# A change to a kernel

A Trainium2 kernel in raw Bass. Each change is traced through the code before it is run; then its result is given, and at the end why.

## The inputs

From the reference program:

~~~python
D_MODEL = 1024
BATCH = 1
SEQ = 512
DEPTH = 1
DEC_BATCH = 8
DEC_SEQ = 8
PAST_LEN = 4096
PAGE_SIZE = 128
CHUNK = 128
A_GROUPS = 4
A_WIDTH = 1024
A_GDIM = A_WIDTH // A_GROUPS
DN_HEADS = 8
DN_KDIM = 128
DN_VDIM = 128
DN_QK = DN_HEADS * DN_KDIM
DN_V = DN_HEADS * DN_VDIM
DN_CONV_CH = 2 * DN_QK + DN_V
CONV_W = 4
DN_CHUNK = 64
N_GROUPS = 4
EXP_PER_GROUP = 8
N_EXPERTS = N_GROUPS * EXP_PER_GROUP
TOP_K = 2
D_EXPERT = 256
N_MOD = 6
EPS = 1e-6
IN_SIZES = (A_WIDTH, A_WIDTH, DN_CONV_CH, DN_V, DN_HEADS, DN_HEADS, D_MODEL, D_MODEL)
IN_WIDTH = A_WIDTH * 2 + DN_CONV_CH + DN_V + DN_HEADS * 2 + D_MODEL * 2
kernel_name = 'hybrid_gmlp_gdn_hmoe_step'
~~~

The reference program's inputs, by name, type and shape:

~~~text
x_prompt: float32 [1, 512, 1024]
x_sample: float32 [8, 8, 1024]
c_prompt: float32 [1, 1024]
c_sample: float32 [8, 1024]
state_conv: float32 [1, 8, 3, 3072]
state_delta: float32 [1, 8, 8, 128, 128]
w_ada: float32 [1, 1024, 6144]
b_ada: float32 [1, 6144]
norm1: float32 [1, 1024]
norm2: float32 [1, 1024]
w_in: float32 [1, 1024, 8208]
conv_w: float32 [1, 4, 3072]
a_log: float32 [1, 8]
dt_bias: float32 [1, 8]
dn_norm: float32 [1, 128]
ln_v_w: float32 [1, 1024]
ln_v_b: float32 [1, 1024]
w_s: float32 [1, 4, 128, 128]
b_s: float32 [1, 4, 128]
w_pa: float32 [1, 1024, 1024]
w_pb: float32 [1, 1024, 1024]
w_o: float32 [1, 1024, 1024]
w_rg: float32 [1, 1024, 4]
b_rg: float32 [1, 4]
w_re: float32 [1, 1024, 32]
b_re: float32 [1, 32]
w_e_gate: float32 [1, 4, 8, 1024, 256]
w_e_up: float32 [1, 4, 8, 1024, 256]
w_e_down: float32 [1, 4, 8, 256, 1024]
final_norm: float32 [1024]
~~~

## The kernel

This version passes the check below. Parts that the changes do not touch are left out, as marked.

~~~python
import math
import numpy as np
import concourse.bass as bass
from concourse import mybir
from contextlib import ExitStack, contextmanager
F32 = mybir.dt.float32
BF16 = mybir.dt.bfloat16
I32 = mybir.dt.int32
U32 = mybir.dt.uint32
U16 = mybir.dt.uint16
ALU = mybir.AluOpType
ACT = mybir.ActivationFunctionType
AX = mybir.AxisListType
D = 1024
KC = D // 128
SEQ = 512
# ... lines 17 to 19 left out
NT = 5
ROWS = [128] * 4 + [NB * NS]
H = 8
EPS = 1e-6
NG, NE, KTOP, DE = 4, 32, 2, 256
GW = 512
# ... lines 26 to 29 left out
def tile_cols(t):
    return slice(128 * t, 128 * t + ROWS[t])
# ... lines 32 to 36 left out
class Stream:
# ... lines 38 to 42 left out
        def add(name, w, col, width=GW):
# ... lines 44 to 52 left out
        for gate, col, w in (("ga", 6160, ins["w_pa"][0]), ("gb", 7184, ins["w_pb"][0])):
# ... lines 54 to 57 left out
    def load(self, sp, n, free=None):
# ... lines 59 to 64 left out
    def load_chunks(self, sp, n, lo, hi, arrived):
        src, width = self.src[n]
        sp.dma_start(self.ring[:, n % 2, lo:hi, 0:width], src[:, lo:hi]).then_inc(arrived, 16)
# ... lines 68 to 75 left out
    def sem(name):
        mine.append(nc.alloc_semaphore(name=name))
        return mine[-1]
# ... lines 79 to 83 left out
    sb = lambda name, shape, dt=F32: ctx.enter_context(nc.sbuf_tensor(name, shape, dt))
    m.ident = sb("ident", [128, 128])
    m.ones = sb("ones", [128, 1])
# ... lines 87 to 101 left out
    def keep(ap, pattern, base, mult, op=ALU.is_ge, fill=0.0):
# ... lines 103 to 116 left out
def phase_front(nc, m, ins, outs, st, psum):
    with ExitStack() as ctx:
        sb = lambda name, shape, dt=F32: ctx.enter_context(nc.sbuf_tensor(name, shape, dt))
        sem = ctx.enter_context(semaphores(nc))
# ... lines 121 to 131 left out
        xt = sb("xt", [128, NT, D])
        T = nc.alloc_sbuf_tensor_at("zu_T", [128, 4, 4, HALF], F32, offset=xt_at)
        sq = sb("x_sq", [128, D])
        ss = sb("x_ss", [128, NT])
        rs = sb("x_rs", [128, NT])
# ... lines 137 to 149 left out
        S = nc.alloc_sbuf_tensor_at("zu_S", [128, 2, 4, 128], F32, offset=srow_at)
# ... lines 151 to 175 left out
        with nc.Block() as block:
# ... lines 177 to 204 left out
            def _(pool):
# ... lines 206 to 213 left out
                g.memset(ss[:, :], 1.0).then_inc(init, 1)
# ... lines 215 to 217 left out
                for t in range(NT):
                    pool.wait_ge(xsq, t + 1)
                    q = rs[:, t:t + 1]
                    g.tensor_scalar(q, ss[:, t:t + 1], 1.0 / D, EPS, ALU.mult, ALU.add).then_inc(xstep, 1)
# ... lines 222 to 237 left out
            def _(act):
# ... lines 239 to 241 left out
                for t in range(4):
                    act.dma_start(xt[:, t, :], ins["x_prompt"][0, tile_cols(t), :]).then_inc(xloaded[t], 16)
                act.dma_start(xt[0:64, 4, :], ins["x_sample"].rearrange("b s d -> (b s) d")).then_inc(xloaded[4], 16)
# ... lines 245 to 250 left out
                for t in range(NT):
# ... lines 252 to 254 left out
                    a.activation(sq[0:ROWS[t], :], xt[0:ROWS[t], t, :], ACT.Square, accum_out=ss[0:ROWS[t], t:t + 1]).then_inc(xsq, 1)
                    if t == 0:
                        act.wait_ge(init, 2)
                        for q in range(4):
                            act.dma_start(bada[32 * q:32 * q + 9, 0:4].rearrange("p (h k) c -> p h (k c)", h=2),
                                          ins["b_ada"][0, D * (q // 2):D * (q // 2) + D].rearrange("(h x n) -> x h n", h=2, x=2)[q % 2].partition_broadcast(9)).then_inc(bloaded, 16)
                def modulate(h):
# ... lines 262 to 264 left out
                    for c in range(4 * h + 1, 4 * h + 4, 2):
                        a.activation(m.hT[:, c, 0:SEQ], m.hT[:, c, 0:SEQ], ACT.Identity, bias=shift1[:, c, 0:1], scale=scale1[:, c, 0:1]).then_inc(hod, 1)
                modulate(0)
                for q in range(4):
                    act.dma_start(bada[32 * q:32 * q + 9, 4:12], ins["b_ada"][0].rearrange("(j q c) -> q j c", q=4, c=128)[q, 4:12].partition_broadcast(9)).then_inc(brest, 16)
                act.dma_start(srow[:, :], ins["state_conv"][0].rearrange("b j c -> (b j) c")).then_inc(sload, 16)
                modulate(1)
                for i, (j, t) in enumerate(ZV_ORDER):
# ... lines 273 to 280 left out
                    if i == 2:
                        act.dma_start(lnw[:, :], ins["ln_v_w"][0].partition_broadcast(128)).then_inc(pload, 16)
                        act.dma_start(lnb[:, :], ins["ln_v_b"][0].partition_broadcast(128)).then_inc(pload, 16)
                        act.dma_start(bsr[:, :, :], ins["b_s"][0].partition_broadcast(128)).then_inc(pload, 16)
# ... lines 285 to 289 left out
                for i in range(PAIRS):
                    c = PLAIN + 2 * i
                    act.wait_ge(zmm, 7 * i + 1)
                    a.copy(m.aT[:, c, early], zu_bank(i, 0)).then_inc(p1d, 1)
# ... lines 294 to 448 left out
            def _(dve):
# ... lines 450 to 457 left out
                def scale_x(t):
                    dve.wait_ge(xrs, t + 1)
                    v.tensor_scalar(xt[0:ROWS[t], t, :], xt[0:ROWS[t], t, :], rs[0:ROWS[t], t:t + 1], None, ALU.mult).then_inc(xsc, 1)
# ... lines 461 to 479 left out
                def modulate(h):
# ... lines 481 to 493 left out
                    for c in range(4 * h, 4 * h + 4, 2):
                        v.tensor_scalar(m.hT[:, c, 0:SEQ], m.hT[:, c, 0:SEQ], scale1[:, c, 0:1], shift1[:, c, 0:1], ALU.mult, ALU.add).then_inc(hev, 1)
# ... lines 496 to 606 left out
    for hf in range(2):
# ... lines 608 to 625 left out
def phase_mid(nc, m, ins, outs, st, psum):
    with ExitStack() as ctx:
        sem = ctx.enter_context(semaphores(nc))
        two = lambda name: [sem(f"{name}_{g}") for g in range(2)]
        base, zz_base = m.mid_base, m.zz_base
        def at(name, shape, offset, dt=F32, start=None):
# ... lines 632 to 642 left out
        LB, XT, pr = at("L_blocks", [128, 32, 32], 40960), at("X_blocks", [128, 32, 32], 45056), at("products", [128, 1024], 49152)
# ... lines 644 to 660 left out
        S = at("S", [128, H, 128], 0, start=ring1)
        r = at("r", [128, H, 128], 4096, start=ring1)
        w = at("w", [128, H, 128], 8192, start=ring1)
        sq = at("o_sq", [128, H, 128], 12288, start=ring1)
# ... lines 665 to 692 left out
        sqd, msd, fstep, fod, ond, otr, zd = two("o_sq"), two("ms_done"), sem("fo_step"), two("fo_done"), two("on_done"), two("o_tr"), two("gated")
# ... lines 694 to 705 left out
        earlier = lambda n: stage(n)[:, HIST:HIST + HALF]
# ... lines 707 to 711 left out
        bank = lambda b: psum[:, b, :].rearrange("p (h c) -> p h c", h=4)
# ... lines 713 to 752 left out
        with nc.Block() as block:
            @block.sync
            def _(sp):
# ... lines 756 to 758 left out
                sp.dma_start(dtb[:, :], ins["dt_bias"][0].partition_broadcast(128)).then_inc(dpl, 16)
                sp.dma_start(alog[:, :], ins["a_log"][0].partition_broadcast(128)).then_inc(dpl, 16)
# ... lines 761 to 764 left out
                sp.dma_start(LT[:, :, :], m.gc_dram[0:32, :].partition_broadcast(128)).then_inc(gcb, 16)
                sp.dma_start(LT4[:, :, :], m.gc_dram[32:40, 0:64].partition_broadcast(64)).then_inc(gcb, 16)
# ... lines 767 to 782 left out
                sp.dma_start(m.t_dram, pr[:, :].rearrange("p (i c) -> p i c", c=32)).then_inc(xout, 16)
# ... lines 784 to 818 left out
            def _(pool):
                p = nc.gpsimd
                p.memset(wba[:, :, :], 0.0).then_inc(init, 1)
                p.memset(m.ss[:, :, :], 1.0).then_inc(init, 1)
# ... lines 823 to 907 left out
            def _(act):
                a = nc.scalar
                def evacuate(n):
# ... lines 911 to 917 left out
                    a.copy(newz(n)[:, :, HIST:], psum[:, b + 1, SEQ - HALF:HALF].rearrange("p (b s) -> p b s", s=NS)).then_inc(zev, 1)
                def apply_silu(n):
                    act.wait_ge(conv, n + 1)
                    a.activation(qkvT[:, CH[n], 0:SEQ], y[:, n % 2, 0:SEQ], ACT.Silu)
                    a.activation(qkvT[:, CH[n], SEQ:TOK].rearrange("p (b s) -> p b s", s=NS), newy(n), ACT.Silu).then_inc(silu, 1)
                def square(n):
# ... lines 924 to 929 left out
                    a.activation(sqn[:, :], psum[0:64, 5, 0:128], ACT.Square, accum_out=m.ss[0:64, 4, CH[n]:CH[n] + 1]).then_inc(qsq, 1)
                def stage_p1(i):
# ... lines 932 to 935 left out
                    a.copy(earlier(n), psum[:, 7 * i % 4, 0:HALF]).then_inc(p1d, 1)
# ... lines 937 to 950 left out
                def prepare(n):
                    if n == 1:
                        act.wait_ge(bamm, 1)
                        a.copy(baT[:, 0:HALF], psum[:, 6, 0:HALF])
                        a.copy(baT[:, HALF:TOK], psum[:, 7, 0:HALF]).then_inc(baev, 1)
# ... lines 956 to 1016 left out
                def keep_last(i):
# ... lines 1018 to 1020 left out
                    a.copy(cout[:, i % 2, :], psum[0:27, 6 + i % 2, :]).then_inc(cev, 1)
# ... lines 1022 to 1067 left out
                def keep_w(t):
                    for g in G2:
# ... lines 1070 to 1073 left out
                        a.copy(w_of(t)[0:ROWS[t], hs(g)], bank(2 + g)[0:ROWS[t]]).then_inc(wcp[g], 1)
# ... lines 1075 to 1113 left out
            def _(pe):
# ... lines 1115 to 1408 left out
                for hh in range(H):
# ... lines 1410 to 1428 left out
                    if 1 <= hh < 6 or hh == 7:
                        n, hf = (3, 1) if hh == 7 else ((hh + 1) // 2, (hh + 1) % 2)
# ... lines 1431 to 1436 left out
            def _(dve):
# ... lines 1438 to 1573 left out
                v.tensor_copy(pr[:, :].rearrange("p (i c) -> p i c", c=32), XT[:, :, :].rearrange("p c i -> p i c")).then_inc(subd, 1)
# ... lines 1575 to 1611 left out
                def gate(t):
# ... lines 1613 to 1688 left out
OVER_BLOCKS = 18
LONE = NE // 2
LONE_AT = 8
FIXED = NE // 2 + 1
STEPS = (NE + OVER_BLOCKS) // 2
LAST = FIXED - 1
# ... lines 1695 to 1704 left out
def block_pair(s):
    if s > LONE or s < LONE_AT:
        return s
    return LONE if s == LONE_AT else s - 1
class Region:
    def __init__(self, nc, offset):
        self.nc, self.offset = nc, offset
    def __call__(self, name, shape, dt=F32):
        x = self.nc.alloc_sbuf_tensor_at(name, shape, dt, offset=self.offset)
        size = 2 if dt == BF16 else 4
        for n in shape[1:]:
            size *= n
        self.offset += -(-size // 32) * 32
        return x
# ... lines 1719 to 1721 left out
    rows = lambda name, offset: nc.alloc_sbuf_tensor_at(name, [128, 2, 2, D], F32, offset=offset)
    m.spare = (ring + 49152, ring + 83968)
# ... lines 1724 to 1735 left out
class Routing:
    def __init__(self, nc, m, sem):
# ... lines 1738 to 1740 left out
        self.mv, self.both = small("mv", [128, 2, NT]), small("both", [128, NT, NE], BF16)
# ... lines 1742 to 1745 left out
        self.ones, self.const = keep("ones_row", [128, 128]), keep("logit_const", [128, 36])
# ... lines 1747 to 1760 left out
        self.table_done, self.weight_logits = sem("table_done"), sem("r_weight_logits")
# ... lines 1762 to 1765 left out
def choose_experts(nc, dve, m, r, lo, hi, part):
    v = nc.vector
    n = hi - lo
    at = slice(lo, hi)
# ... lines 1770 to 1795 left out
def split_pairs(nc, dve, m, r, lo, hi):
    v = nc.vector
    at, shape = slice(lo, hi), [128, 2, hi - lo, NE // 2]
    one = r.one[:, :, at, :].rearrange("p k t (s u) -> p k t s u", u=2)
    for k in range(2):
        last = v.tensor_tensor(r.onehot_step[:, k, at, :], one[:, k, :, :, 0], one[:, k, :, :, 1], ALU.add)
    last.then_inc(r.split, 1)
    dve.wait_ge(r.split, 1 if lo == 0 else 2)
    for x, part in enumerate((r.high, r.low)):
        for k in range(2):
            last = v.tensor_tensor(r.parts[:, x, k, at, :], r.onehot_step[:, k, at, :],
                                   part[:, k, at].unsqueeze(2).broadcast_to([128, hi - lo, NE // 2]), ALU.mult)
def slot_rows_of(nc, dve, m, r, lo, hi, counts):
    v = nc.vector
    at, n = slice(lo, hi), hi - lo
# ... lines 1811 to 1814 left out
    dve.wait_ge(r.counted, 1 if lo == 0 else 2)
# ... lines 1816 to 1823 left out
    for k in range(2):
        for p in range(lo, hi):
            last = v.tensor_scalar(r.onehot_slot[:, k, p, :], m.slots[:, :], r.v[:, k, p:p + 1], None, ALU.is_equal)
    last.then_inc(r.hot, 1)
def load_x(eng, ins, m, p):
    if ORDER[p] == 4:
        return eng.dma_start(m.x2[p][0:64, :], ins["x_sample"].rearrange("b s d -> (b s) d"))
    return eng.dma_start(m.x2[p][:, :], ins["x_prompt"][0, tile_cols(ORDER[p]), :])
def merge_programs(nc, m, ins, st, psum, sem):
    sb = lambda offset, name, shape, dt=F32: Region(nc, m.merge_base + offset)(name, shape, dt)
# ... lines 1834 to 1838 left out
    ss, rstd = sb(96256, "x2_ss", [128, NT + 1]), sb(96288, "x2_rstd", [128, NT])
    wr = Region(nc, m.spare[0])("w_router", [128, KC, 36])
    S = sb(51200, "S_weights", [128, 2, 3, 4, 128])
    Th = sb(63488, "T_h", [128, 3, 4, HALF])
# ... lines 1843 to 1848 stand in the diff
    modn = sb(51200, "mod_new", [128, 3, D])
    h2T = Region(nc, m.spare[1])("h2T", [128, KC, 128])
    xld, mld, nld, rld = sem("x2_loaded"), sem("mod_loaded"), sem("mod_new_loaded"), sem("router_loaded")
    gev, mev, init = sem("gate_ev"), sem("m_ev"), sem("m_init")
    prod, win, sd, td, hd = sem("pair_mm"), sem("pair_sum"), sem("S_done"), sem("T_done"), sem("T_h_done")
    p1d = sem("p1_kept")
    omm, oev, x2d, sc2 = sem("o_mm"), sem("o_ev"), sem("x2_done"), sem("sc2_done")
# ... lines 1856 to 1868 left out
    gate = lambda i: tile_of(i) % 2 == 0
    gev_after = lambda i: 4 + 2 * sum(gate(k) for k in range(i + 1))
    mev_after = lambda i: sum((0 if gate(k) else 2 if tile_of(k) < 4 else 4) for k in range(i + 1))
    mixer = lambda q: m.aT if q < 4 else m.zzT
    half = token_half
    n0, n1 = (lambda j: slice(128 * j, 128 * j + 128)), (lambda j: slice(256 + 128 * j, 384 + 128 * j))
    def sync(sp):
# ... lines 1876 to 1887 left out
        for p, t in enumerate(ORDER[:END]):
            sp.wait_ge(x2d, 2 * p + 2)
            sp.dma_start(m.x2_dram[tile_cols(t), :], m.x2[p][0:ROWS[t], :]).then_inc(x2st if p < EARLY_POS else x2st_late, 16)
            if p == 1:
                sp.wait_ge(h2d, 2)
                for late in range(EARLY_POS, NT):
                    load_x(sp, ins, m, late).then_inc(xlate[late - EARLY_POS], 16)
            if p == EARLY_POS - 1:
                sp.wait_ge(h2d, EARLY_POS)
                sp.wait_ge(x2st, 16 * EARLY_POS)
# ... lines 1898 to 1903 stand in the diff
        sp.wait_ge(h2st[0], 48)
        sp.wait_ge(h2st[1], 32)
        load_down(sp, m, ins, 1, (2, 3))
    def gpsimd(pool):
        p = nc.gpsimd
        p.memset(ss[:, :], 1.0).then_inc(init, 1)
# ... lines 1910 to 1919 left out
        pool.dma_start(m.rbias[:, 0:NG], ins["b_rg"][0].partition_broadcast(128)).then_inc(rld, 16)
        pool.dma_start(m.rbias[:, NG:36], ins["b_re"][0].partition_broadcast(128)).then_inc(rld, 16)
        pool.wait_ge(prod, 7 * PAIRS)
        p.memset(r.ones[:, :], 1.0).then_inc(init, 1)
        for t in range(NT):
            pool.wait_ge(xsq, t + 1)
            q = rstd[:, t:t + 1]
            p.tensor_scalar(q, ss[:, t:t + 1], 1.0 / D, EPS, ALU.mult, ALU.add).then_inc(rsd, 1)
            pool.wait_ge(rsd, 2 * t + 1)
            if t == END:
                pool.wait_ge(xsq, NT + 1)
                p.tensor_scalar(q, ss[:, NT:NT + 1], 1.0 / D, q, ALU.mult, ALU.add).then_inc(rsd, 1)
                pool.wait_ge(rsd, 2 * t + 2)
            p.tensor_tensor(q, q, m.half[:, 0:1], ALU.pow).then_inc(rsd, 1)
    def scalar(act):
        a = nc.scalar
        for p in range(EARLY_POS):
            load_x(act, ins, m, p).then_inc(xld, 16)
        act.wait_ge(m.delta0_late, 32)
        act.dma_start(modp[:, :, :], m.mod_dram[0, 2 * D:5 * D].partition_broadcast(128)).then_inc(mld, 16)
        act.dma_start(n2[:, :], ins["norm2"][0].partition_broadcast(128)).then_inc(mld, 16)
# ... lines 1941 to 1943 left out
        for i in range(PAIRS):
# ... lines 1945 to 1950 left out
            a.copy(u[:, 0, :], psum[:, 7 * i % 8, 0:HALF]).then_inc(p1d, 1)
            if not gate(i):
                continue
# ... lines 1954 to 1959 left out
        for b in range(NB):
            act.dma_start(modn[NS * b:NS * b + NS], m.mod_dram[1 + b, 2 * D:5 * D].partition_broadcast(NS)).then_inc(nld, 16)
            act.dma_start(modn[64 + NS * b:64 + NS * b + NS, 0, :], m.mod_dram[1 + b, 2 * D:3 * D].partition_broadcast(NS)).then_inc(nld, 16)
# ... lines 1963 to 1966 left out
        a.copy(h2[64:65, 1, :], modp[64:65, 1, :]).then_inc(shd, 1)
        def square(p):
            rows = PROWS[p]
            act.wait_ge(x2d, 2 * p + 2)
            if p:
                act.wait_ge(xsq, p)
            a.activation(junk[0:rows, :], m.x2[p][0:rows, :], ACT.Square, accum_out=ss[0:rows, p:p + 1]).then_inc(xsq, 1)
        def square_half(j):
            cols = slice(GW * j, GW * j + GW)
            act.wait_ge(x2d, 2 * END + j + 1)
            act.wait_ge(xsq, END + j)
            a.activation(junk[:, cols], m.x2[END][:, cols], ACT.Square, accum_out=ss[:, END + j:END + j + 1]).then_inc(xsq, 1)
        def store_h2(p):
            act.wait_ge(h2d, p + 1)
            act.dma_start(m.h2_dram[tile_cols(ORDER[p]), :], h2[0:PROWS[p], p % 2, :]).then_inc(h2st[p % 2], 16)
        def keep_h2T(p):
# ... lines 1983 to 1986 left out
            a.copy(h2T[:, :, 0:rows].rearrange("p (a c) t -> p a c t", a=2),
                   psum[:, 4:6, :].rearrange("p a (c t) -> p a c t", t=128)[:, :, :, 0:rows]).then_inc(h2ev, 1)
        def keep_half(j):
            act.wait_ge(x4tr, j + 1)
            act.wait_ge(lmm, END)
            a.copy(h2T[:, 4 * j:4 * j + 4, :].rearrange("p c t -> p (c t)"), psum[:, 4 + j, :]).then_inc(h2ev, 1)
# ... lines 1993 to 2002 left out
        act.dma_start(m.x2_dram[tile_cols(ORDER[END]), :], m.x2[END][:, :]).then_inc(x2st_late, 16)
        keep_half(1)
        store_h2(END)
    def tensor(pe):
        te = nc.tensor
# ... lines 2008 to 2079 left out
        def constant_logits():
            pe.wait_ge(ld, 2)
            te.matmul(psum[:, 7, 64:100], r.ones[64:65, :], m.logits[64:65, 1, :], start=True, stop=True).then_inc(cmm, 1)
        three = lambda x: x.unsqueeze(1).broadcast_to([x.shape[0], 3, NE])
        two = lambda x: x.unsqueeze(1).broadcast_to([x.shape[0], 2, NE])
        cut = lambda x: x.rearrange("p (t e) -> p t e", e=NE)
        both = r.both
# ... lines 2087 to 2105 left out
        def table(lo, hi):
            pe.wait_ge(r.hot, 1 if lo == 0 else 2)
# ... lines 2108 to 2141 left out
    def vector(dve):
# ... lines 2143 to 2221 left out
        def residual(p, j):
# ... lines 2223 to 2230 left out
            v.tensor_tensor(x, x, xs[0:rows, j, :], ALU.add).then_inc(x2d, 1)
# ... lines 2232 to 2241 left out
        def scaled(j):
            cols = slice(GW * j, GW * j + GW)
# ... lines 2244 to 2246 left out
            dve.wait_ge(x2d, 2 * END + j + 1)
            v.tensor_tensor(h2[:, END % 2, cols], m.x2[END][:, cols], modp[:, 2, cols], ALU.mult).then_inc(xwd, 1)
# ... lines 2249 to 2294 left out
        v.tensor_scalar(m.pairs[:, 0:NE // 2], psum[:, 2, 128:144], -1.0, EMPTY, ALU.mult, ALU.add).then_inc(r.table_done, 1)
        dve.wait_ge(r.table_done, 1)
        v.tensor_scalar(m.toks[:, 0:NE // 2], m.pairs[:, 0:NE // 2], 1, None, ALU.logical_shift_right).then_inc(r.table_done, 1)
# ... lines 2298 to 2320 left out
def expert_programs(nc, m, ins, psum, sem):
    sb = Region(nc, m.merge_base + 49152)
    ac = sb("act", [128, 2, DE])
    sb = Region(nc, m.merge_base + 51200)
# ... lines 2325 to 2339 stand in the diff
    z, incl = sb("z", [128, NE + 1]), sb("incl", [128, NE])
    r_, e_, z_, s0, q, ind, t_, blk, side_, step_, slot = (sb(n, [128, 2 * NT]) for n in (
        "r_", "e_", "z_", "s0", "q", "ind", "t_", "blk", "side_", "step_", "slot"))
    ovf, ovi = sb("ovf", [128, OVER_BLOCKS + 1]), sb("ovi", [128, OVER_BLOCKS])
    ps, ax = sem("r_pool"), sem("r_act")
    m.all_scattered = sem("all_scattered")
    h2d, h2tr, h2st, ld = (m.merged[n] for n in ("h2d", "h2tr", "h2st", "ld"))
    over_hot, over_tabled, over_table = sem("over_onehot"), sem("over_tabled"), sem("over_table_done")
    overd, constd = sem("over_done"), sem("route_constants_used")
    onesr = m.rc[:, 32:64]
# ... lines 2350 to 2356 stand in the diff
    xtr, xev, gmm, sgd, acd, atr, aev, dmm, yev = (sem(n) for n in (
        "moe_xtr", "moe_xev", "moe_gu", "moe_silu", "moe_act", "moe_atr", "moe_aev", "moe_down", "moe_yev"))
    m.yev = yev
    first_half_used = sem("gu_first_half_used")
    side = lambda u: slice(CAP * u, CAP * u + CAP)
    def all_steps(eng, run, after=lambda hi: None):
        run(0, FIXED)
        eng.wait_ge(overd, 1)
        n = eng.value_load(m.over[0:1, OVER_BLOCKS:OVER_BLOCKS + 1], min_val=0, max_val=OVER_BLOCKS)
        with eng.If(n > 0):
            run(FIXED, STEPS)
            after(STEPS)
            eng.nop()
        with eng.Else():
            after(FIXED)
            eng.nop()
    def sync(sp):
# ... lines 2374 to 2376 left out
        def experts(s):
            pair = block_pair(s)
# ... lines 2379 to 2383 left out
        def run(lo, hi):
            for s in range(lo - WD_BUFS if lo else 0, hi):
# ... lines 2386 to 2391 left out
                elif max(lo, GU_BUFS) <= g < hi:
# ... lines 2393 to 2397 left out
                if max(lo, WD_BUFS) <= d < hi:
                    sp.wait_ge(dmm, s + 1)
                    load_down(sp, m, ins, d, experts(d))
            sp.wait_ge(gmm, hi if lo else hi - 2)
        all_steps(sp, run)
    def gpsimd(pool):
# ... lines 2404 to 2408 left out
        def gather(s):
            if s >= 2:
                pool.wait_ge(xtr, s - 1)
            p.indirect_dma_start(out=xg[:, s % 2, :], out_offset=None, in_=m.h2_dram[:, :],
                                 in_offset=bass.IndirectOffsetOnAxis(ap=m.toks[:, block_pair(s):block_pair(s) + 1], axis=0),
                                 bounds_check=last_tok, oob_is_err=False).then_inc(gth[s % 2], 16)
        def scatter(s):
            pool.wait_ge(yev, s + 1)
            p.indirect_dma_start(out=m.y_dram[:, :], out_offset=bass.IndirectOffsetOnAxis(ap=m.pairs[:, block_pair(s):block_pair(s) + 1], axis=0),
                                 in_=yo[:, s % 2, :], in_offset=None,
                                 bounds_check=last_pair, oob_is_err=False).then_inc(sct[s % 2], 16)
        def run(lo, hi):
            pool.wait_ge(r.table_done, 2)
            gather(lo)
            gather(lo + 1)
            if lo == 0:
                p.memset(m.y_last[:, :], 0.0).then_inc(ps, 1)
                pool.wait_ge(ps, 1)
                c = block_pair(LAST)
                p.indirect_dma_start(out=m.y_dram[:, :], out_offset=bass.IndirectOffsetOnAxis(ap=m.pairs[:, c:c + 1], axis=0),
                                     in_=m.y_last[:, :], in_offset=None,
                                     bounds_check=last_pair, oob_is_err=False).then_inc(zeroed, 16)
            for s in range(lo, hi):
                if s + 2 < hi:
                    if s + 2 == LONE_AT:
                        pool.wait_ge(over_table, 2)
                    gather(s + 2)
                if s != LAST:
                    scatter(s)
        def scattered(hi):
            pool.wait_ge(zeroed, 16)
            pool.wait_ge(sct[0], 16 * even(hi - 1))
            pool.wait_ge(sct[1], 16 * (hi // 2))
        all_steps(pool, run, scattered)
        p.memset(m.fin_ss[:, :], 1.0).then_inc(m.all_scattered, 1)
    def scalar(act):
        a = nc.scalar
# ... lines 2446 to 2451 stand in the diff
        def run(lo, hi):
            for s in range(lo, hi):
                act.wait_ge(gmm, s + 1)
# ... lines 2455 to 2468 stand in the diff
        def x_transposes(s):
            pe.wait_ge(gth[s % 2], 16 * (s // 2 + 1))
            if s >= 1:
# ... lines 2472 to 2475 left out
        def gate_up(s):
            pe.wait_ge(*((m.gu_first_half, 64) if s == LAST else (m.gu_loaded[s % GU_BUFS], gu_count(s))))
# ... lines 2478 to 2480 left out
            for c in range(KC):
                if s == LAST and c == KC // 2:
# ... lines 2483 to 2494 left out
        def down(s):
            pe.wait_ge(aev, s + 1)
            pe.wait_ge(m.wd_loaded[s % WD_BUFS], 32 * (s // WD_BUFS + 1))
            pe.wait_ge(*((yev, s) if s else (lkd, 1)))
            for hf in range(2):
                for c in range(2):
                    for u in range(1 if s == LONE_AT else 2):
                        last = te.matmul(psum[side(u), 4 + hf, :], aT[:, s % 2, c, side(u)], wd[s % WD_BUFS][:, u, c, 512 * hf:512 * hf + 512],
                                         start=c == 0, stop=c == 1)
            last.then_inc(dmm, 1)
# ... lines 2505 to 2512 left out
        def over_tables():
            pe.wait_ge(over_hot, 1)
            for i in range(2 * NT):
                n = PROWS[i % NT]
                for x in range(2):
# ... lines 2518 to 2526 stand in the diff
                if s == 1:
                    over_tables()
                if s + 1 < hi:
# ... lines 2530 to 2532 left out
        all_steps(pe, run)
    def vector(dve):
# ... lines 2535 to 2543 left out
        def weights():
# ... lines 2545 to 2550 left out
            tt(wl[:, :, :], r.onehot_step[:, :, :, block_pair(LAST)], m.w[:, :, :].rearrange("p t k -> p k t"), ALU.mult)
# ... lines 2552 to 2563 left out
        def over_counts():
# ... lines 2565 to 2567 left out
            step(v.tensor_scalar(ovf[:, 0:OVER_BLOCKS], ovf[:, 0:OVER_BLOCKS], float(NE - 1), None, ALU.min))
            step(v.tensor_scalar(ovf[:, OVER_BLOCKS:], incl[:, NE - 1:NE], -1.0, 0.0, ALU.add, ALU.max))
            v.tensor_copy(m.over[:, :], ovf[:, :]).then_inc(overd, 1)
        def over_pairs():
            tt(pr[:, :, :], one2, m.iota[:, 0:32].unsqueeze(1).broadcast_to([128, 2 * NT, NE]), ALU.mult)
            step(v.tensor_reduce(e_[:, :], pr[:, :, :], AX.X, ALU.add))
            step(v.tensor_scalar(r_[:, :], value, SIDE - 1.0, -SIDE, ALU.is_gt, ALU.mult))
            tt(r_[:, :], r_[:, :], value, ALU.add)
            tt(pr[:, :, :], one2, z[:, 0:NE].unsqueeze(1).broadcast_to([128, 2 * NT, NE]), ALU.mult)
            step(v.tensor_reduce(z_[:, :], pr[:, :, :], AX.X, ALU.add))
        def over_slots():
# ... lines 2579 to 2581 left out
            step(v.scalar_tensor_tensor(s0[:, :], q[:, :], -float(CAP), r_[:, :], ALU.mult, ALU.add))
            tt(t_[:, :], q[:, :], z_[:, :], ALU.add)
            step(v.scalar_tensor_tensor(t_[:, :], t_[:, :], float(NE - 1), ind[:, :], ALU.add, ALU.mult))
# ... lines 2585 to 2589 left out
            step(v.scalar_tensor_tensor(slot[:, :], side_[:, :], float(CAP), s0[:, :], ALU.mult, ALU.add))
            step(v.tensor_tensor(obs[:, :, :], m.iota[:, NE // 2:STEPS].unsqueeze(1).broadcast_to(pairs),
# ... lines 2592 to 2594 left out
            for i in range(2 * NT):
                last = v.tensor_scalar(osl[:, i, :], m.iota[:, :], slot[:, i:i + 1], None, ALU.is_equal)
            last.then_inc(over_hot, 1)
            dve.wait_ge(over_hot, 1)
            v.nop().then_inc(constd, 1)
        def over_table_columns():
            dve.wait_ge(over_tabled, 1)
# ... lines 2602 to 2607 stand in the diff
                dve.wait_ge(gmm, s - 1)
            v.tensor_copy(xT[:, s % 2].rearrange("p (a c) s -> p a (c s)", a=2), psum[:, 2:4, :]).then_inc(xev, 1)
# ... lines 2610 to 2626 stand in the diff
                dve.wait_ge(atr, s + 1)
                if s >= 2:
                    dve.wait_ge(dmm, s - 1)
# ... lines 2630 to 2635 stand in the diff
    return 64 * (s // GU_BUFS + 1) + (64 if s % GU_BUFS == 0 and s >= GU_BUFS else 0)
def load_gate_up_half(sp, m, ins, s, experts, h):
    cs = slice(KC // 2 * h, KC // 2 * (h + 1))
    for u, e in enumerate(experts):
        for k, name in enumerate(("w_e_gate", "w_e_up")):
            w = ins[name][0].rearrange("g e (p c) f -> (g e) p c f", p=128)
            sp.dma_start(m.gu[s % GU_BUFS][:, u, k, cs], w[e][:, cs]).then_inc(m.gu_loaded[s % GU_BUFS], 16)
def load_gate_up(sp, m, ins, s, experts):
    if s == LAST:
        for h in range(2):
            cs = slice(KC // 2 * h, KC // 2 * (h + 1))
# ... lines 2647 to 2652 left out
    for u, e in enumerate(experts):
        for k, name in enumerate(("w_e_gate", "w_e_up")):
            w = ins[name][0].rearrange("g e (p c) f -> (g e) p c f", p=128)
            for h in range(parts):
                cs = slice(KC // parts * h, KC // parts * (h + 1))
# ... lines 2658 to 2665 left out
def load_down(sp, m, ins, s, experts):
    parts = 2 // len(experts)
    for u, e in enumerate(experts):
        w = ins["w_e_down"][0].rearrange("g e (p c) d -> (g e) p c d", p=128)
        for h in range(parts):
            cs = slice(2 // parts * h, 2 // parts * (h + 1))
            sp.dma_start(m.wd[s % WD_BUFS][:, u, cs], w[e][:, cs]).then_inc(m.wd_loaded[s % WD_BUFS], 16)
# ... lines 2673 to 2692 stand in the diff
    def sync(sp):
        def load_x(t, to):
            sp.dma_start(x2[0:ROWS[t], t, :], m.x2_dram[tile_cols(t), :]).then_inc(to, 16)
# ... lines 2696 to 2702 stand in the diff
            sp.dma_start(gn[NS * b:NS * b + NS], m.mod_dram[1 + b, 5 * D:].partition_broadcast(NS)).then_inc(g2ld, 16)
# ... lines 2704 to 2715 stand in the diff
            sp.dma_start(dst, out(t)).then_inc(m.y_stored, 16)
        sp.wait_ge(m.y_stored, 16 * NT)
    def gpsimd(pool):
        p = nc.gpsimd
        for t in range(NT):
            q = rs[:, t:t + 1]
            pool.wait_ge(fq, t + 1)
            p.tensor_scalar(q, ss[:, t:t + 1], 1.0 / D, EPS, ALU.mult, ALU.add).then_inc(fr, 1)
            pool.wait_ge(fr, 2 * t + 1)
            p.tensor_tensor(q, q, m.half[:, 0:1], ALU.pow).then_inc(fr, 1)
    def scalar(act):
        a = nc.scalar
        act.wait_ge(m.all_scattered, 1)
        for t in range(EARLY):
            act.wait_ge(yl[t], 16)
            a.activation(y[t][:, 0, :], y[t][:, 0, :], ACT.Copy, scale=m.w[:, POS[t], 0:1]).then_inc(yw, 1)
        for t in range(NT):
            act.wait_ge(x3, t + 1)
            if t:
                act.wait_ge(fq, t)
            a.activation(sq[0:ROWS[t], :], x(t), ACT.Square, accum_out=ss[0:ROWS[t], t:t + 1]).then_inc(fq, 1)
    def tensor(pe):
        te = nc.tensor
        pe.wait_ge(dg, 1)
# ... lines 2740 to 2748 stand in the diff
            pe.wait_ge(yl[t], 16)
            if t == 4:
                pe.wait_ge(x3, 1)
            acc = psum[0:r, banks(t), :]
# ... lines 2753 to 2759 stand in the diff
    def vector(dve):
        v = nc.vector
        for t in range(EARLY, NT):
# ... lines 2763 to 2769 stand in the diff
            dve.wait_ge(fr, 2 * t + 2)
            dve.wait_ge(ysum, t + 1)
            v.scalar_tensor_tensor(out(t), x(t), rs[0:ROWS[t], t:t + 1], fn[0:ROWS[t], :], ALU.mult, ALU.mult).then_inc(fo, 1)
# ... lines 2773 to 2799 stand in the diff
    return dict(sync=sync, gpsimd=gpsimd, scalar=scalar, tensor=tensor, vector=vector)
def phase_tail(nc, m, ins, outs, st, psum):
    with ExitStack() as ctx:
        sem = ctx.enter_context(semaphores(nc))
# ... lines 2804 to 2825 left out
def program(nc, ins, outs):
    ctx = ExitStack()
    with ctx:
        m = Mem()
        sb = lambda name, shape, dt=F32: ctx.enter_context(nc.sbuf_tensor(name, shape, dt))
        m.mod_dram = nc.dram_tensor("mod_scratch", (9, 6 * D), F32, kind="Internal").ap()
        m.h2_dram, m.x2_dram = (nc.dram_tensor(n, (TOK, D), F32, kind="Internal").ap() for n in ("h2_scratch", "x2_scratch"))
# ... lines 2833 to 2835 left out
        m.y_dram = nc.dram_tensor("pair_scratch", (2 * TOK, D), F32, kind="Internal").ap()
# ... lines 2837 to 2840 left out
        psum = ctx.enter_context(nc.psum_tensor("ps", [128, 8, 512], F32))
# ... lines 2842 to 2845 left out
        m.pairs, m.toks = sb("pairs", [128, STEPS], U32), sb("toks", [128, STEPS], U32)
        with ExitStack() as mixers:
# ... lines 2848 to 2858 left out
            m.ss = msb("ss_qk", [128, NT, 16])
# ... lines 2860 to 2868 left out
_OUTS = [("y_prompt", (1, SEQ, D)), ("y_sample", (NB, NS, D)), ("conv_prompt", (1, 1, HIST, 3 * D)),
         ("conv_sample", (1, NB, HIST, 3 * D)), ("delta_prompt", (1, 1, H, 128, 128)),
         ("delta_sample", (1, NB, H, 128, 128)), ("chunk_v_sample", (1, NB, NS, D))]
# ... lines 2872 to 2882 left out
~~~

## The check

Each version is built for the chip and then run in the instruction-level simulator with its race detector on. The run must end, and the outputs must be finite and agree with the reference within bounds. A version can fail by a data race, a semaphore race, a deadlock, NaN or inf, wrong values, a read of memory that it has not written, or a refusal by the build. The simulator fills memory that was never written with NaN and refuses most reads of bytes that still belong to an earlier tile. The race detector takes semaphore waits and drains, with what follows from them, as order. Queue order serves between TensorE's matmuls and transposes, except in the row-tile case below; on another engine it does not order a compute instruction's write after an earlier compute instruction's read, whatever the distance. It also counts as data races, when nothing orders them, two engines on one PSUM bank and 32-partition quadrant, reads included; two matmuls from different row tiles of one tiling mode into one bank and quadrant; and two Pool instructions in which different Q7 cores both read or both write the same 16 partitions, the cores being counted from each operand's start partition. A wait on an engine's compute instruction covers its earlier compute instructions. Most reads of SBUF or PSUM bytes last written under another tensor's name are refused, padding included.

## Change 1, to the kernel above

~~~diff
--- before.py
+++ after.py
@@ -1843,6 +1843,8 @@
     wo1 = sb(63488, "w_o_second", [128, KC, GW])
     modp = sb(79872, "mod_prompt", [128, 3, D])
     n2 = sb(92160, "norm2b", [128, D])
+    m.gp_base = m.merge_base + 77824
+    m.gp, m.gate_row_loaded = sb(77824, "g2_prompt", [128, D]), sem("gate_row_loaded")
     junk = sb(18432, "x2_sq_out", [128, D], BF16)
     xs = sb(20480, "x2_step", [128, 2, GW])
     h2 = sb(24576, "h2", [128, 2, D])
@@ -1898,6 +1900,8 @@
                 load_down_of(sp, m, ins, 2, 0, 4)
         sp.wait_ge(omm, 10)
         load_gate_up_of(sp, m, ins, 2, 0, 4)
+        sp.wait_ge(x2d, 2 * NT)
+        sp.dma_start(m.gp[0:1, :], m.mod_dram[0:1, 5 * D:]).then_inc(m.gate_row_loaded, 16)
         sp.wait_ge(h2d, NT)
         sp.wait_ge(h2tr, END)
         sp.wait_ge(x4tr, 2)
@@ -2325,15 +2329,18 @@
     xg = sb("x_gathered", [128, 2, D])
     xT, aT = sb("xT", [128, 2, KC, 128]), sb("actT", [128, 2, 2, 128])
     m.y_last = Region(nc, m.spare[1])("y_last", [128, D])
+    early_use = Region(nc, m.spare[1])
     wide = Region(nc, sb.offset)
     slot_rows, ovc = wide("slot_rows", [128, 2 * NT, 128]), wide("ovc", [128, OVER_BLOCKS, NE])
     yo = sb("y_block", [128, 2, D])
     assert wide.offset <= sb.offset
+    assert sb.offset == m.gp_base
+    sb = Region(nc, m.gp_base + 4096)
     sg = Region(nc, m.spare[0])("silu_gate", [128, 2, DE])
     r = m.routing
     OVER_STEPS = STEPS - NE // 2
-    pr = sb("prod_all", [128, 2 * NT, NE])
-    osl = sb("onehot_over_slot", [128, 2 * NT, 128], BF16)
+    pr = early_use("prod_all", [128, 2 * NT, NE])
+    osl = early_use("onehot_over_slot", [128, 2 * NT, 128], BF16)
     obs = sb("onehot_over_step", [128, 2 * NT, OVER_STEPS], BF16)
     obl = sb("over_parts", [128, 2, 2 * NT, OVER_STEPS], BF16)
     nov = sb("nov", [128, NE])
@@ -2350,7 +2357,9 @@
     gu, wd = m.gu, m.wd
     m.fin_ss = sb("fin_ss", [128, NT])
     m.rows_of, wl = sb("rows_of", [128, TOK]), sb("weight_last", [128, 2, NT])
+    prompt, other = sb("slot_of_prompt", [128, STEPS]), sb("slot_of_new", [128, STEPS])
     assert sb.offset <= m.merge_base + 87232
+    gate_spread, gate_kept, masked, rows_gated = sem("gate_spread"), sem("gate_kept"), sem("slots_masked"), sem("prompt_rows_gated")
     zeroed, lwd, lmd, lkd = sem("last_rows_zeroed"), sem("slot_rows_done"), sem("rows_of_mm"), sem("rows_of_kept")
     even = lambda s: s // 2 + 1 - int(s >= LAST)
     gth, sct = ([sem(f"{n}{i}") for i in range(2)] for n in ("gathered", "scattered"))
@@ -2446,6 +2455,8 @@
         act.wait_ge(r.weight_logits, 2)
         a.activation(r.gx[:, :, :], r.gx[:, :, :], ACT.Exp).then_inc(ax, 1)
         a.activation(m.w[:, :, 1], m.w[:, :, 1], ACT.Exp).then_inc(ax, 1)
+        act.wait_ge(gate_spread, 1)
+        a.copy(m.gp[:, :].rearrange("p (a d) -> p a d", a=2), psum[:, 4:6, :]).then_inc(gate_kept, 1)
         act.wait_ge(lmd, 1)
         a.copy(m.rows_of[:, 0:SEQ], psum[:, 4, :])
         a.copy(m.rows_of[:, SEQ:TOK], psum[:, 5, 0:TOK - SEQ]).then_inc(lkd, 1)
@@ -2455,14 +2466,6 @@
                 if s >= 2:
                     act.wait_ge(acd, s - 1)
                 a.activation(sg[:, s % 2, :], psum[:, s % 2, 0:DE], ACT.Silu).then_inc(sgd, 1)
-                act.wait_ge(dmm, s + 1)
-                if s == LAST:
-                    act.wait_ge(zeroed, 16)
-                    a.copy(m.y_last[:, :].rearrange("p (a d) -> p a d", a=2), psum[:, 4:6, :]).then_inc(yev, 1)
-                    continue
-                if s >= 2:
-                    act.wait_ge(sct[s % 2], 16 * (s // 2 if s % 2 else even(s - 2)))
-                a.copy(yo[:, s % 2, :].rearrange("p (a d) -> p a d", a=2), psum[:, 4:6, :]).then_inc(yev, 1)
         all_steps(act, run)
     def tensor(pe):
         te = nc.tensor
@@ -2518,9 +2521,17 @@
                     last = te.matmul(psum[:, 7, 256:256 + OVER_STEPS], osl[0:n, i, :], obl[0:n, x, i, :],
                                      start=i == x == 0, stop=i == 2 * NT - 1 and x == 1)
             last.then_inc(over_tabled, 1)
+        def spread_gate():
+            pe.wait_ge(m.gate_row_loaded, 16)
+            for hf in range(2):
+                last = te.matmul(psum[:, 4 + hf, :], r.ones[0:1, :], m.gp[0:1, 512 * hf:512 * hf + 512], start=True, stop=True)
+            last.then_inc(gate_spread, 1)
         def run(lo, hi):
+            if lo == 0:
+                spread_gate()
             x_transposes(lo)
             if lo == 0:
+                pe.wait_ge(gate_kept, 1)
                 rows_of_last()
             for s in range(lo, hi):
                 gate_up(s)
@@ -2602,6 +2613,20 @@
             v.tensor_scalar(m.pairs[:, NE // 2:STEPS], psum[:, 7, 256:256 + OVER_STEPS], -1.0, EMPTY, ALU.mult, ALU.add).then_inc(over_table, 1)
             dve.wait_ge(over_table, 1)
             v.tensor_scalar(m.toks[:, NE // 2:STEPS], m.pairs[:, NE // 2:STEPS], 1, None, ALU.logical_shift_right).then_inc(over_table, 1)
+        def mask(cols):
+            v.tensor_scalar(prompt[:, cols], m.toks[:, cols], float(SEQ), None, ALU.is_lt).then_inc(masked, 1)
+            v.tensor_scalar(other[:, cols], m.toks[:, cols], float(SEQ), None, ALU.is_ge).then_inc(masked, 1)
+        def gate_rows(s):
+            dve.wait_ge(dmm, s + 1)
+            if s >= 2 and s != LAST:
+                dve.wait_ge(sct[s % 2], 16 * (s // 2 if s % 2 else even(s - 2)))
+            c = block_pair(s)
+            dve.wait_ge(masked, 2 if c < NE // 2 else 4)
+            rows = (m.y_last[:, :] if s == LAST else yo[:, s % 2, :]).rearrange("p (a d) -> p a d", a=2)
+            gate = m.gp[:, :].rearrange("p (a d) -> p a d", a=2)
+            v.scalar_tensor_tensor(rows, psum[:, 4:6, :], prompt[:, c:c + 1], gate, ALU.mult, ALU.mult).then_inc(rows_gated, 1)
+            dve.wait_ge(rows_gated, s + 1)
+            v.scalar_tensor_tensor(rows, psum[:, 4:6, :], other[:, c:c + 1], rows, ALU.mult, ALU.add).then_inc(yev, 1)
         def x_evacuate(s):
             dve.wait_ge(xtr, s + 1)
             if s >= 2:
@@ -2610,17 +2635,23 @@
         def run(lo, hi):
             if lo == 0:
                 weights()
+                dve.wait_ge(r.table_done, 2)
+                mask(slice(0, NE // 2))
             x_evacuate(lo)
             if lo == 0:
                 over_blocks()
                 over_counts()
+                dve.wait_ge(zeroed, 16)
                 over_pairs()
+                dve.wait_ge(gate_kept, 1)
             for s in range(lo, hi):
                 if s == 1:
                     over_slots()
                 dve.wait_ge(sgd, s + 1)
                 if s == 1:
                     over_table_columns()
+                    dve.wait_ge(over_table, 2)
+                    mask(slice(NE // 2, STEPS))
                 if s >= 2:
                     dve.wait_ge(atr, s - 1)
                 v.tensor_tensor(ac[:, s % 2, :], sg[:, s % 2, :], psum[:, s % 2, DE:2 * DE], ALU.mult).then_inc(acd, 1)
@@ -2630,6 +2661,7 @@
                 v.tensor_copy(aT[:, s % 2].rearrange("p c s -> p (c s)"), psum[:, 6 + s % 2, 0:256]).then_inc(aev, 1)
                 if s + 1 < hi:
                     x_evacuate(s + 1)
+                gate_rows(s)
         all_steps(dve, run)
     return dict(sync=sync, gpsimd=gpsimd, scalar=scalar, tensor=tensor, vector=vector)
 def gu_count(s):
@@ -2673,20 +2705,20 @@
 def final_programs(nc, m, ins, outs, psum, sem):
     sb = Region(nc, m.kept_rows)
     x2 = sb("x2_again", [128, NT, D])
-    gp, gn, fn = sb("g2_prompt", [128, D]), sb("g2_new", [64, D]), sb("final_norm_b", [128, D])
+    gn, fn = sb("g2_new", [64, D]), sb("final_norm_b", [128, D])
     y = [Region(nc, m.gu_base + 8192 * t if t < 4 else m.y_base)(f"y_pairs{t}", [128, 2, D]) for t in range(NT)]
     sb = Region(nc, m.merge_base + 103616)
     diag = sb("diag_weight", [128, NT, 2, 128])
-    yg = sb("y_gated", [128, 2, D])
+    yg = sb("y_gated", [64, D])
     sb = Region(nc, m.merge_base + 87232)
-    sq, y_last_g = sb("fin_sq", [128, D]), sb("y_last_gated", [128, D])
-    EARLY = 2
-    ss, rs = m.fin_ss, sb("fin_rs", [128, NT])
-    gpld, g2ld, x2ld, x2late = sem("g2_prompt_loaded"), sem("g2_loaded"), sem("x2_reloaded"), [sem(f"x2_reloaded{t}") for t in range(EARLY, NT)]
+    sq = sb("fin_sq", [128, D])
+    EARLY = 3
+    ss, rs = m.fin_ss, Region(nc, m.merge_base + 95424)("fin_rs", [128, NT])
+    g2ld, x2ld, x2late = sem("g2_loaded"), sem("x2_reloaded"), [sem(f"x2_reloaded{t}") for t in range(EARLY, NT)]
     yl = [sem(f"y_loaded{t}") for t in range(NT)]
     dg, ysum, gated, x3, fq, fr, fo = (sem(n) for n in (
         "diag_done", "y_summed", "y_gated_done", "x3_done", "f_sq", "f_rs", "f_out"))
-    yw, ye, lg = sem("first_row_weighted"), sem("early_sums"), sem("y_last_gated_done")
+    yw, ye = sem("first_row_weighted"), sem("early_sums")
     x = lambda t: x2[0:ROWS[t], t, :]
     out = lambda t: y[t][0:ROWS[t], 0, :]
     banks = lambda t: slice(2 * (0, 1, 3, 2, 0)[t], 2 * (0, 1, 3, 2, 0)[t] + 2)
@@ -2696,7 +2728,6 @@
         def load_y(t):
             r = ROWS[t]
             sp.dma_start(y[t][0:r], m.y_dram[256 * t:256 * t + 2 * r, :].rearrange("(p k) d -> p k d", k=2)).then_inc(yl[t], 16)
-        sp.dma_start(gp[:, :], m.mod_dram[0, 5 * D:].partition_broadcast(128)).then_inc(gpld, 16)
         for t in range(EARLY):
             load_x(t, x2ld)
         for b in range(NB):
@@ -2704,12 +2735,12 @@
         sp.wait_ge(m.all_scattered, 1)
         for t in range(3):
             load_y(t)
-        load_x(2, x2late[2 - EARLY])
         sp.dma_start(fn[:, :], ins["final_norm"].partition_broadcast(128)).then_inc(g2ld, 16)
-        load_y(3)
-        load_x(3, x2late[3 - EARLY])
-        load_y(4)
-        load_x(4, x2late[4 - EARLY])
+        for t in range(EARLY, 3):
+            load_x(t, x2late[t - EARLY])
+        for t in range(3, NT):
+            load_y(t)
+            load_x(t, x2late[t - EARLY])
         for t in range(NT):
             sp.wait_ge(fo, t + 1)
             dst = outs["y_prompt"][0, tile_cols(t), :] if t < 4 else outs["y_sample"].rearrange("b s d -> (b s) d")
@@ -2740,9 +2771,9 @@
         for t in range(NT):
             r = ROWS[t]
             if t < EARLY:
-                pe.wait_ge(lg, 1)
+                pe.wait_ge(m.yev, FIXED)
                 for hf in range(2):
-                    last = te.matmul(psum[:, banks(t).start + hf, :], m.rows_of[:, tile_cols(t)], y_last_g[:, 512 * hf:512 * hf + 512],
+                    last = te.matmul(psum[:, banks(t).start + hf, :], m.rows_of[:, tile_cols(t)], m.y_last[:, 512 * hf:512 * hf + 512],
                                      start=True, stop=True)
                 last.then_inc(ysum, 1)
                 continue
@@ -2753,7 +2784,6 @@
             for hf in range(2):
                 for k in range(2):
                     te.matmul(acc[:, hf, :], diag[0:r, t, k, 0:r], y[t][0:r, k, 512 * hf:512 * hf + 512], start=k == 0, stop=False)
-            pe.wait_ge(m.yev, FIXED)
             for hf in range(2):
                 last = te.matmul(acc[:, hf, :], m.rows_of[:, tile_cols(t)], m.y_last[:, 512 * hf:512 * hf + 512], start=False, stop=True)
             last.then_inc(ysum, 1)
@@ -2763,7 +2793,6 @@
             for k in range(2):
                 last = v.tensor_scalar(diag[:, t, k, :], m.ident[:, :], m.w[:, POS[t], k:k + 1], None, ALU.mult)
         last.then_inc(dg, 1)
-        dve.wait_ge(gpld, 16)
         dve.wait_ge(x2ld, 16 * EARLY)
         def finish(t):
             dve.wait_ge(g2ld, 16 * (NB + 1))
@@ -2773,27 +2802,23 @@
         def early(t):
             dve.wait_ge(yw, t + 1)
             v.scalar_tensor_tensor(y[t][:, 0, :], y[t][:, 1, :], m.w[:, POS[t], 1:2], y[t][:, 0, :], ALU.mult, ALU.add).then_inc(ye, 1)
-            dve.wait_ge(ye, 3 * t + 1)
-            v.tensor_tensor(y[t][:, 0, :], y[t][:, 0, :], gp[:, :], ALU.mult).then_inc(ye, 1)
-            dve.wait_ge(ye, 3 * t + 2)
+            dve.wait_ge(ye, 2 * t + 1)
             v.tensor_tensor(x(t), x(t), y[t][:, 0, :], ALU.add).then_inc(ye, 1)
-        dve.wait_ge(m.yev, FIXED)
-        v.tensor_tensor(y_last_g[:, :], m.y_last[:, :], gp[:, :], ALU.mult).then_inc(lg, 1)
         for t in range(NT):
             r = ROWS[t]
+            two = lambda a: a.rearrange("p (a d) -> p a d", a=2)
             if t < EARLY:
                 early(t)
-                dve.wait_ge(ysum, t + 1)
-                dve.wait_ge(ye, 3 * t + 3)
-                xt = x(t).rearrange("p (a d) -> p a d", a=2)
-                v.tensor_tensor(xt, xt, psum[:, banks(t), :], ALU.add).then_inc(x3, 1)
+                dve.wait_ge(ye, 2 * t + 2)
             else:
                 dve.wait_ge(x2late[t - EARLY], 16)
-                dve.wait_ge(ysum, t + 1)
-                v.tensor_tensor(yg[0:r, t % 2, :].rearrange("p (a d) -> p a d", a=2), psum[0:r, banks(t), :],
-                                (gp if t < 4 else gn)[0:r, :].rearrange("p (a d) -> p a d", a=2), ALU.mult).then_inc(gated, 1)
-                dve.wait_ge(gated, t - EARLY + 1)
-                v.tensor_tensor(x(t), x(t), yg[0:r, t % 2, :], ALU.add).then_inc(x3, 1)
+            dve.wait_ge(ysum, t + 1)
+            rows = psum[0:r, banks(t), :]
+            if t == 4:
+                v.tensor_tensor(two(yg[:, :]), rows, two(gn[:, :]), ALU.mult).then_inc(gated, 1)
+                dve.wait_ge(gated, 1)
+                rows = two(yg[:, :])
+            v.tensor_tensor(two(x(t)), two(x(t)), rows, ALU.add).then_inc(x3, 1)
             if t:
                 finish(t - 1)
         finish(NT - 1)
~~~

### Trace

1. Inventory.
- Merge: `m.gp` at merge_base+77824 (4096 B, "g2_prompt"), semaphore `gate_row_loaded`. SP waits `x2d` 2·NT and loads row 0.
- Expert allocations: `pr`, `osl` move to `spare[1]`, over `y_last`; `sb` restarts at gp_base+4096; `prompt`, `other` and four semaphores are new.
- ACT: copies banks 4 and 5 into `m.gp`; its `yev` copy is removed.
- PE: `spread_gate` into banks 4 and 5, then a `gate_kept` wait before `rows_of_last`.
- DVE: `mask`, `gate_rows`, waits on `zeroed` and `gate_kept`.
- Final: `gp`, `y_last_g`, `lg` go; EARLY becomes 3; `gn`, `fn` move down 4096 B; `yg` has 64 rows; load order and sums change.

2. Space and asserts. From 51200: `xg` 8192 to 59392, `xT` 8192 to 67584, `aT` 2048 to 69632, `yo` 8192 to 77824. `assert sb.offset == m.gp_base` holds. `slot_rows` 5120 plus `ovc` 2304 is 7424, within `yo`. From 81920: `obs` 192, `obl` 384, `nov` 128, `z` 160, `incl` 128, eleven small ones at 64 are 704, `ovf` 96, `ovi` 96: 83808. Then `fin_ss` 32, `rows_of` 2304, `wl` 64, two masks 256: 86464, under 87232. `pr` 1280 plus `osl` 2560 is 3840, under 4096.

3. Does the row load overwrite live bytes? `wo1` covers 63488 to 79872 and `modp` 79872 to 92160, so `m.gp` covers the tail of `wo1` and half of `modp[:, 0]`. `sp.wait_ge(x2d, 2 * NT)` comes after all ten residual halves, which consume the output matmuls and gate 1. The later DVE multiply reads `modp[:, 2, cols]`, and ACT's row copy reads `modp[64:65, 1, :]`; both are outside. Some residual lines are left out; the final addition's completion covers DVE's earlier reads.

4. Is `spread_gate` legal? `r.ones[0:1, :]` with `m.gp[0:1, 512 * hf:...]` is K=1, M=128, N=512, one bank each. Both operands start at partition 0. Row 0 is DMA-written under the same name and PE waits `gate_row_loaded` 16. `r.ones` got a whole memset from Pool. The broadcast is one product per output.

5. Can it hit a reader of banks 4 and 5? The last printed merge reader is ACT's `keep_half(j)`, with `h2ev`. PE's last logits consume `h2T`, hence must follow `h2ev`; those lines are left out. Next, ACT waits `gate_spread` and copies, and PE waits `gate_kept` before `rows_of_last` reuses the banks. ACT's full write of `m.gp` follows PE's read of row 0 through `gate_spread`.

6. Startup cycle? SP's last wait before the row is x2d. PE then spreads, ACT copies after `weight_logits` 2, which DVE supplies earlier. Pool needs `table_done` 2, issues gathers 0 and 1, memsets `y_last` and scatters zeros. DVE waits `zeroed` before `over_pairs` and `gate_kept` before the loop. None of these printed predecessors needs DVE's later loop.

7. `spare[1]` by name: Pool's `y_last`, its DMA read, `zeroed` 16, then DVE writes `pr` and `osl`. `osl` is read by PE in `over_tables` at s=1; DVE waits `over_tabled` in `over_table_columns`. Only at s=16 does DVE write all of `y_last`, so PE later reads bytes last written as `y_last`. Bodies of `weights` and `over_blocks` are partly left out; the printed uses of `pr` begin in `over_pairs`.

8. Masks. `mask(slice(0, NE // 2))` follows `table_done` 2 and gives `masked` 2. At s=1 `over_table` 2 precedes the second mask, giving 4. Trips: s=0 c=0 waits 2; s=7 c=7; s=8 c=16 waits 4; s=9 c=8; s=16 c=15 waits 2; s=17 c=17 waits 4. Token ids below 512 are prompt rows; `toks` is the pair number shifted right by one. Empty ids are not scattered.

9. `gate_rows`. First operation: psum·prompt·gate; second: psum·other + rows. Each has one PSUM tensor input and one SBUF tensor input starting at partition 0; the Trainium skill's PSUM page allows VectorE one PSUM tensor input. `rows_gated` s+1 orders the same-engine read after write, at s=0 (1), s=8 (9), s=24 (25). For s=8 `down` writes only side 0; side 1 holds earlier written data.

10. Removed ACT waits. `dmm` s+1 and the `sct` waits moved to DVE: s=2 needs even(0)=1, so 16; s=3 needs 16; s=18 needs even(16)=8, so 128. `zeroed` was waited before `over_pairs`. ACT still has `gmm` s+1 and `acd` s−1 for `sg`. At s=0, `yo` overlays `ovc` and `slot_rows`: `dmm` 1 follows PE's `lkd` wait and `aev` 1, which covers DVE's earlier reads.

11. Loop deadlock? DVE at s copies `aT`, evacuates `xT` for s+1, then waits `dmm` s+1. `down(s)` needs `aev` s+1 and `yev` s, both already issued. Pool issues gather(s+1) in iteration s−1 before scatter(s−1), needing `xtr` s and older `yev`. At iteration 6 it waits `over_table` 2, produced at DVE's s=1. No cycle; PE's exact lines 2530 to 2532 are left out.

12. Final PSUM. t=0,1,2 use banks 0–1, 2–3, 6–7 after `m.yev` 17. PE has already completed its steps through `down`, which waits `aev`, so banks 6 and 7 are drained. t=3 uses banks 4–5 after `yl[3]`, whose load follows `all_scattered` and so the last scatter's `yev`. t=4 reuses banks 0–1 after x3 1.

13. Final sums. `ye` runs 1,2 / 3,4 / 5,6, matched by 2t+1 and 2t+2. `x2ld` needs 48 from three loads; `x2late` has two semaphores for t=3,4. Prompt rows are gated once before scattering; t=4 is multiplied by `gn` once, its `y_last` share raw. `fin_rs` stays at 95424.

14. Early load of `x2[2]`: it now precedes `all_scattered`. Does its source or destination need that? Destination is kept_rows+8192 to 12288, between regions already loaded early (0 to 8192, and old `gp` at 20480). The wait on `x2st_late`, should tile 2 be stored late, stands in no printed line; lines 2374 to 2376 and 2804 to 2825 are left out. This stays open. New `gn` lies where `gp` was loaded at the same moment, and `fn` follows `all_scattered`.

15. Weighing. No printed line yields a failure. The riskiest access is the early `load_x(2, x2ld)`, whose closing wait is not printed; a failure there would be a data race. The other risky one, DVE's reuse of `y_last` bytes, is closed by `dve.wait_ge(zeroed, 16)`. The forecast is that the version will pass.

Verdict before the run: it passes the check (chance of passing: 73 in 100).

### Result

The version passed the check. It also gave the right result on a Trainium2 chip.

## Why change 1 passed

A near version failed with a data race:

~~~text
PsumBankConflict: PSUM bank conflict (core 0): Activation READ(ps) and the earlier DVE READ(ps) both use PSUM bank 4, partitions 0-31, and nothing orders them: the earlier instruction is DVE instruction #1169 and engine Activation is only synchronized with DVE instructions through #1168.
Prior Instruction I-9954 : DVE TensorTensor wait:S[moe_down]>=17 out=[dt.float32@y_last_gated_5629_set:[[1024, 128], [1, 1024]]] in=[dt.float32@ps_set+2048:[[4096, 128], [1, 1024]], dt.float32@g2_prompt_5571_set:[[1024, 128], [1, 1024]]] op=AluOpType.mult  update:S[y_last_gated_done]++1
[cut]
~~~

From that version to this one (the hunks that bear on the fault; 3 others are left out):

~~~diff
--- before.py
+++ after.py
@@ -2469,7 +2467,4 @@
                     act.wait_ge(acd, s - 1)
                 a.activation(sg[:, s % 2, :], psum[:, s % 2, 0:DE], ACT.Silu).then_inc(sgd, 1)
-                if s == LAST:
-                    act.wait_ge(dmm, s + 1)
-                    a.copy(m.y_last[:, :].rearrange("p (a d) -> p a d", a=2), psum[:, 4:6, :]).then_inc(yev, 1)
         all_steps(act, run)
     def tensor(pe):
@@ -2624,22 +2619,13 @@
         def gate_rows(s):
             dve.wait_ge(dmm, s + 1)
-            if s >= 2:
+            if s >= 2 and s != LAST:
                 dve.wait_ge(sct[s % 2], 16 * (s // 2 if s % 2 else even(s - 2)))
             c = block_pair(s)
             dve.wait_ge(masked, 2 if c < NE // 2 else 4)
-            rows = yo[:, s % 2, :].rearrange("p (a d) -> p a d", a=2)
+            rows = (m.y_last[:, :] if s == LAST else yo[:, s % 2, :]).rearrange("p (a d) -> p a d", a=2)
             gate = m.gp[:, :].rearrange("p (a d) -> p a d", a=2)
             v.scalar_tensor_tensor(rows, psum[:, 4:6, :], prompt[:, c:c + 1], gate, ALU.mult, ALU.mult).then_inc(rows_gated, 1)
-            dve.wait_ge(rows_gated, s + 1 - int(s > LAST))
+            dve.wait_ge(rows_gated, s + 1)
             v.scalar_tensor_tensor(rows, psum[:, 4:6, :], other[:, c:c + 1], rows, ALU.mult, ALU.add).then_inc(yev, 1)
-        def gate_last(hi):
-            if hi == FIXED:
-                dve.wait_ge(dmm, FIXED)
-                y = psum[:, 4:6, :]
-            else:
-                dve.wait_ge(yev, hi)
-                y = m.y_last[:, :].rearrange("p (a d) -> p a d", a=2)
-            v.tensor_tensor(m.y_last_gated[:, :].rearrange("p (a d) -> p a d", a=2), y,
-                            m.gp[:, :].rearrange("p (a d) -> p a d", a=2), ALU.mult).then_inc(m.last_gated, 1)
         def x_evacuate(s):
             dve.wait_ge(xtr, s + 1)
@@ -2676,7 +2662,6 @@
                 if s + 1 < hi:
                     x_evacuate(s + 1)
-                if s != LAST:
-                    gate_rows(s)
-        all_steps(dve, run, gate_last)
+                gate_rows(s)
+        all_steps(dve, run)
     return dict(sync=sync, gpsimd=gpsimd, scalar=scalar, tensor=tensor, vector=vector)
 def gu_count(s):
~~~

The easiest place to break is PSUM banks 4 and 5. They serve `spread_gate`, `rows_of_last` and every `down(s)`, and both ACT and DVE read them.

This version orders those readers. ACT's `m.gp` copy raises `gate_kept`, which PE awaits before `rows_of_last`. ACT's `rows_of` copies raise `lkd`. PE awaits `(lkd, 1)` before `down(0)`, and `dmm` releases DVE. From then on both reads in each step are DVE's, in `gate_rows(s)`, the last step included. `yev` returns the banks to PE. DVE's write of `y_last` is ordered after Pool's memset and its DMA because it has waited `zeroed`.

The near version kept an ACT copy at `s == LAST` behind `act.wait_ge(dmm, s + 1)`. In `gate_last`, DVE with `hi == FIXED` waited `dmm` for the same 17 and also read `psum[:, 4:6, :]`. Nothing ordered the two. The message names the DVE multiply into `y_last_gated` and an Activation read of bank 4. That read is likely the copy to `m.y_last`, since its destination is not printed. Routing LAST through `gate_rows(s)` removes ACT's read.

The deciding rule stands in the message and in the Trainium skill's PSUM page: two engines on one bank and quadrant collide, reads included.

The trace in hindsight. The forecast was right. Steps 9 and 10 carry it, with the move to DVE and the `dmm` wait. The trace never asked whether ACT and DVE could read banks 4 and 5 together; `lkd` appears in step 10 only for `yo`.

Step 12's closure for t=3 is incomplete. With `hi` 17, LAST is not scattered, so `all_scattered` covers `yev` only through 16. PE's earlier `pe.wait_ge(m.yev, FIXED)` at t=0 supplies 17.

Steps 3, 5, 6, 7 and 11 leaned partly on left-out lines. Step 14's doubt about `load_x(2, x2ld)` is settled for this check by the pass; the line that orders it is not printed.

To carry over. When PSUM evacuation moves from one engine to another, list every remaining reader of those banks, the last step included. Two readers on different engines, in one PSUM bank and quadrant, released by the same matmul semaphore value still need an order between them.
